# A change to a kernel

A Trainium2 kernel in raw Bass. Each change is traced through the code before it is run; then its result is given, and at the end why.

## The inputs

From the reference program:

~~~python
D_MODEL = 1024
BATCH = 1
SEQ = 512
DEPTH = 2
DEC_BATCH = 8
DEC_SEQ = 1
PAST_LEN = 1024
PAGE_SIZE = 128
ROPE_THETA = 10000.0
LN_EPS = 1e-5
NEG_INF = -1e30
ALPHA = (2 * DEPTH) ** 0.25
BETA = (8 * DEPTH) ** -0.25
N_EVEN = (DEPTH + 1) // 2
N_ODD = DEPTH // 2
WINDOW = 128
SWA_HEADS = 8
SWA_KV_HEADS = 2
SWA_HEAD_DIM = 64
SWA_GROUP = SWA_HEADS // SWA_KV_HEADS
RET_HEADS = 8
RET_DK = 64
RET_DV = 64
RET_CHUNK = 128
SWA_Q_W = SWA_HEADS * SWA_HEAD_DIM
SWA_KV_W = SWA_KV_HEADS * SWA_HEAD_DIM
RET_QK_W = RET_HEADS * RET_DK
RET_V_W = RET_HEADS * RET_DV
EVEN_SPLITS = (SWA_Q_W, SWA_KV_W, SWA_KV_W, RET_QK_W, RET_QK_W, RET_V_W, RET_V_W)
EVEN_IN_W = SWA_Q_W + 2 * SWA_KV_W + 2 * RET_QK_W + 2 * RET_V_W
EVEN_OUT_W = SWA_Q_W + RET_V_W
MLA_HEADS = 8
MLA_Q_RANK = 256
MLA_KV_RANK = 128
MLA_NOPE = 64
MLA_ROPE = 32
MLA_V = 64
MLA_IN_W = MLA_Q_RANK + MLA_KV_RANK + MLA_ROPE
MLA_ROW_W = MLA_KV_RANK + MLA_ROPE
Q_BLOCK = 128
N_MEM = 256
MEM_HEADS = 4
MOE_TOP_K = 2
~~~

The reference program's inputs, by name, type and shape:

~~~text
x_prompt: float32 [1, 512, 1024]
x_sample: float32 [8, 1, 1024]
mem_prompt: float32 [1, 256, 1024]
cache_swa_k: float32 [1, 8, 128, 2, 64]
cache_swa_v: float32 [1, 8, 128, 2, 64]
state_ret: float32 [1, 8, 8, 64, 64]
cache_mla: float32 [1, 80, 128, 160]
page_table: int32 [8, 8]
cache_mem_k: float32 [2, 8, 256, 4, 64]
cache_mem_v: float32 [2, 8, 256, 4, 64]
w_in_even: float32 [1, 1024, 2816]
swa_sink: float32 [1, 8]
ret_gn_g: float32 [1, 512]
ret_gn_b: float32 [1, 512]
w_out_even: float32 [1, 1024, 1024]
w_in_odd: float32 [1, 1024, 416]
mla_q_norm: float32 [1, 256]
mla_kv_norm: float32 [1, 128]
w_uq: float32 [1, 256, 768]
w_uk: float32 [1, 128, 8, 64]
w_uv: float32 [1, 128, 8, 64]
w_out_odd: float32 [1, 512, 1024]
w_mem_q: float32 [2, 1024, 256]
w_mem_k: float32 [2, 1024, 256]
w_mem_v: float32 [2, 1024, 256]
w_mem_o: float32 [2, 256, 1024]
moe_w_group: float32 [2, 1024, 4]
moe_b_group: float32 [2, 4]
moe_w_router: float32 [2, 1024, 16]
moe_b_router: float32 [2, 16]
moe_w_in: float32 [2, 16, 1024, 512]
moe_w_out: float32 [2, 16, 256, 1024]
ln_g: float32 [2, 3, 1024]
ln_b: float32 [2, 3, 1024]
~~~

## The kernel

This version passes the check below. Parts that the changes do not touch are left out, as marked.

~~~python
from contextlib import ExitStack
import numpy as np
import concourse.bass as bass
from concourse import mybir
F32 = mybir.dt.float32
I32 = mybir.dt.int32
U32 = mybir.dt.uint32
ALU = mybir.AluOpType
ACT = mybir.ActivationFunctionType
AX = mybir.AxisListType
P = 128
D = 1024
KD = D // P
SEQ = 512
DB = 8
T = SEQ + DB
HALF = T // 2
NT = 5
ROWS = [128, 128, 128, 128, 8]
# ... lines 20 to 26 left out
ROW_W = 160
# ... lines 28 to 44 left out
LIMITS, TOKENS, UNFILLED, EPSILON, IOTA, OWN, SELECT, HEAD_CHUNK, SAMPLE_OF = 44, 52, 57, 58, 60, 192, 208, 16, 232
LIMIT_OF, FIRST_SLOT, FIRST_OF_BLOCK, DESTS, SMALL = 264, 280, 360, 373, 383
SETS = 5 * NT
def tile_cols(t):
    return slice(t * P, t * P + ROWS[t])
# ... lines 50 to 80 left out
    small = np.zeros((P, SMALL), f)
# ... lines 82 to 98 left out
    row, head = np.arange(P) // 32, np.arange(P) % 32
# ... lines 100 to 108 left out
    before = np.arange(NE)[None, :] < np.arange(NE)[:, None]
# ... lines 110 to 120 left out
MLA_BLOCKS = [(n, h, 2, 128 * (n + 1)) for n in range(4) for h in range(0, 8, 2)]
def sliding_steps(n):
    out = [("S", 0), ("S", 1), ("W", 0)]
    for i in range(n):
# ... lines 125 to 131 stand in the diff
SWA_WEAVE = [[("qr", 1)], [("qr", 2)], [("qr", 3)], [("kr", 0)], [("kr", 1)], [("kr", 2)], [("kr", 3)],
             [("vr", 0)], []]
# ... lines 134 to 140 left out
def keys(text):
    return [tuple(int(w) if w.isdigit() else w for w in word.split(".")) for word in text.split()]
# ... lines 143 to 164 left out
        return (name, l)
    return (*norm_of.get(name, (name, l)), *rest)
# ... lines 167 to 173 stand in the diff
def first_block(e):
    return CAP * e // P
def last_block(e):
    return (CAP * e + CAP - 1) // P
def block_order():
    out = [("X", 0), ("H", 0), ("X", 1)]
    for b in range(BLOCKS_M):
        out += [("H", b + 1)] if b + 1 < BLOCKS_M else []
        out += [("T", b)]
# ... lines 183 to 191 stand in the diff
LAST_ADDS = [(4, 0), (0, 0), (1, 0), (4, 1), (0, 1), (2, 0), (1, 1), (3, 0), (2, 1), (3, 1)]
LAST_DVE = [tuple(int(w) if w.isdigit() else w for w in word.split(".")) for word in
            "s.0 u.0 s.1 f.0 u.1 s.2 f.1 u.2 s.3 f.2 u.3 s.4 f.3 u.4 f.4".split()]
COMBINE_DVE = keys("""a.0 b.0 a.1 n.0 b.1 x.0 a.2 b.2 n.1 a.3 n.2 x.1 b.3 x.2 n.3 r.2 a.4 b.4 x.3 n.4 r.3 x.4 r.4""")
def psum_jobs():
    jobs = []
# ... lines 198 to 203 left out
    for n in range(4):
        jobs += [("retS", n), ("retK", n)] + RET_WEAVE.get(("K", n), [])
        jobs += [("retO", n), ("retU", n)] + RET_WEAVE.get(("U", n), [])
        if n:
# ... lines 208 to 223 stand in the diff
        else:
            jobs += [("rank", 1), ("table", 1)]
# ... lines 226 to 229 left out
def decoder_step(nc, io, outs):
# ... lines 231 to 235 left out
    W = []
    def last_of(key):
        return max(((*key, t) for t in range(NT)), key=lambda k: J[k])
    def piece(name, src, shape, last):
        W.append((name, src, shape, last))
# ... lines 241 to 248 left out
    for l in range(DEPTH):
        if l == 0:
            for i in range(4):
# ... lines 252 to 263 stand in the diff
        piece(("mq", l), io["w_mem_q"][l].rearrange("(p k) n -> p k n", k=KD), (8, 256), last_of(("mq", l)))
        piece(("mo", l), io["w_mem_o"][l].rearrange("(k p) n -> p k n", p=P), (2, 1024), last_of(("y", 3 * l + 1)))
        pieces = []
# ... lines 267 to 292 left out
        before = held.setdefault(slot, [])
# ... lines 294 to 297 left out
    with ExitStack() as ctx:
# ... lines 299 to 302 left out
        PS = ctx.enter_context(nc.psum_tensor("PS", [P, 4, 1024], F32))
        ring = sb("ring", [P, SLOTS, PIECE])
        x = sb("x", [P, NT, D])
        xT = sb("xT", [P, KD, T])
        oT = xT
# ... lines 308 to 314 left out
        small = sb("small", [P, SMALL])
# ... lines 316 to 320 left out
        lnb = sb("lnb", [P, 2, D])
# ... lines 322 to 326 left out
        pbuf = sb("pbuf", [P, 2, 1024])
        pT = sb("pT", [P, 2, 1024])
# ... lines 329 to 334 left out
        st = sb("st", [P, 32])
        bns = sb("bns", [P, 2, 6])
        sums, centre, squares = (bns[:, :, :].rearrange("p a n -> p (a n)")[:, 4 * i:4 * i + 3] for i in range(3))
# ... lines 338 to 341 left out
        at = [0]
        def part(*dims, at0=None):
            n = int(np.prod(dims))
            o = at[0] if at0 is None else at0
            if at0 is None:
                at[0] += n
                assert at[0] <= ARENA, at[0]
            v = arena[:, o:o + n]
            names = "abcde"[:len(dims)]
            if len(dims) > 1:
                v = v.rearrange("p (" + " ".join(names) + ") -> p " + " ".join(names),
                                **{c: d for c, d in zip(names, dims)})
            return v
        qaT = part(4, T)
        kaD = part(2, T)
        qrT = part(4, T)
# ... lines 358 to 368 left out
        S = part(4, 64)
# ... lines 370 to 389 left out
        at[0] = 0
# ... lines 391 to 399 left out
        at[0] = 0
# ... lines 401 to 416 left out
        more = part(NE, STEPS)
# ... lines 418 to 442 left out
        at[0] = 0
# ... lines 444 to 446 left out
        rows = part(NT, ROW_W)
        ckvT = part(T)
        krT4 = part(T)
# ... lines 450 to 457 stand in the diff
        qrS = decay[:, :, :].rearrange("p (a b) (c e) -> p a (b c) e", a=4, e=32)
        qlS = part(DB, 32)
        kvg = cosf[:, 0:P]
        qg = part(2)
        ukT = part(4, P)
        scratch = part(384)
# ... lines 464 to 472 stand in the diff
        ctx_row = part(2, P, at0=1288)
        qr_rep = part(8, P, at0=768)
        pTp = pT[:, :, :].rearrange("p a (g r) -> p a g r", g=NPAGE)
# ... lines 476 to 490 left out
        y_in = [[sem(f"y_in{t}_{c}") for c in range(2)] for t in range(NT)]
# ... lines 492 to 494 left out
        spill_s = [{n: sem(f"spill{l}_{n}") for n in ("weights_in", "xs_in", "pe", "act", "dve", "y_out", "steps", "table_in", "table", "tokens")} for l in range(DEPTH)]
        n_stored = [0]
        def pair(key):
            return PS[:, J[key] % 4, :]
        def full(eng, key):
            n = J[key]
            eng.wait_ge(pair_full[n % 4], n // 4 + 1)
        def free(ins, key):
            ins.then_inc(pair_free[J[key] % 4], 1)
        def taken(eng, key):
            n = J[key]
            eng.wait_ge(pair_free[n % 4], n // 4 + 1)
# ... lines 507 to 511 left out
        def wview(name):
            n = WI[name]
            shape, slot = W[n][2], PLACE[n][0]
            size = int(np.prod(shape))
            if slot < SLOTS:
                v = ring[:, slot, 0:size]
            elif slot < SLOTS + EXTRA_SLOTS:
                at_ = ARENA - (SLOTS + EXTRA_SLOTS - slot) * PIECE
                v = arena[:, at_:at_ + size]
            else:
                at_ = (slot - SLOTS - EXTRA_SLOTS) * PIECE
                v = xT[:, :, :].rearrange("p k n -> p (k n)")[:, at_:at_ + size]
            if len(shape) == 2:
                v = v.rearrange("p (a b) -> p a b", a=shape[0])
            return v
        def landed(eng, name):
            n = WI[name]
            eng.wait_ge(slot_landed[PLACE[n][0]], 16 * (PLACE[n][1] + 1))
# ... lines 530 to 554 left out
        def att_key(kind, step, i):
            return ("mem" + step, int(kind[3]), i) if kind.startswith("mem") else (kind + step, i)
# ... lines 557 to 559 left out
        def _(sp):
# ... lines 561 to 566 left out
            def released(n):
                last = W[n][3]
                if last[0] == "moeH half":
                    sp.wait_ge(s["half_hidden"], BLOCKS_M * last[1] + last[2] + 1)
                else:
                    full(sp, last)
            def load_piece(n):
# ... lines 574 to 581 left out
                elif slot >= SLOTS:
                    for t in (3, 4):
                        full(sp, ("y", 3 * name[1], t))
                    if name[1] == 0 and slot >= under_early_ln:
                        for t in range(NT):
                            wait_normed(sp, 1, t)
                        sp.wait_ge(xs_in[0], 16)
                    sp.wait_ge(s["states_out"], 16 * 2 * (DB + 1))
                    sp.wait_ge(s["stores_out"], 1)
                sp.dma_start(wview(name), src).then_inc(slot_landed[slot], 16)
            def spilled_weights(l, n):
                sem_ = spill_s[l]
                with spilled(sp, l):
                    for slot in range(3):
                        released(max(m for m in range(n) if PLACE[m][0] == slot))
                    for j in range(SPILL):
                        if j:
                            sp.wait_ge(sem_["pe"], PER_SPILL[l][0] * j)
# ... lines 600 to 606 left out
                    sp.wait_ge(sem_["pe"], PER_SPILL[l][0] * SPILL)
                    if l == 0:
                        sp.wait_ge(sem_["y_out"], 16 * SPILL)
            def expert_rows(l):
                for i in range(2):
                    sp.wait_ge(y_out[i], 16 * BLOCKS_M // 2 * (l + 1))
                for t in range(NT):
                    if t >= NT - 2:
                        full(sp, (("memF", 1, 1), ("mkv", 1, 1))[t - NT + 2])
                    for c in range(2):
                        first = c * T + t * P
# ... lines 618 to 624 stand in the diff
                    sp.wait_ge(s["stores_out"], 1)
                    for par in range(2):
                        for b in range(DB):
                            sp.dma_start(ret_s[0, b].rearrange("(j t) k e -> t k j e", t=2)[par],
                                         Ss[par * 64:par * 64 + 64, b, :, :]).then_inc(s["states_out"], 16)
# ... lines 630 to 633 left out
                if l == 0:
                    sp.wait_ge(s["gated_ready"], 5)
# ... lines 636 to 638 left out
            for n in range(len(W)):
# ... lines 640 to 644 left out
                if n == pages_before:
                    sp.wait_ge(s["ptab_in"], 16)
                    sp.wait_ge(s["moe_done"], 1)
# ... lines 648 to 656 left out
            for n, t in enumerate(LAST_TILES):
                dst = y_prompt[0, t * P:t * P + P] if t < 4 else y_sample.rearrange("b s d -> (b s) d")
                if n < NT - 1:
                    sp.wait_ge(s["last_ready"], n + 1)
                    sp.dma_start(dst, x[0:ROWS[t], t, :]).then_inc(s["x_stored"], 16)
                else:
                    for h in range(2):
                        sp.wait_ge(s["last_ready"], n + 1 + h)
                        sp.dma_start(dst[:, 512 * h:512 * h + 512], x[0:ROWS[t], t, 512 * h:512 * h + 512]).then_inc(s["x_stored"], 16)
            sp.wait_ge(s["x_stored"], 16 * (NT + 1))
        @block.gpsimd
        def _(pool):
# ... lines 669 to 682 left out
            def gains(i, t):
                if t == 0:
                    pool.wait_ge(s["ln_in"], 32 * (i + 1))
                    if i % 3 == 1:
                        pool.wait_ge(s["x_out"], 16 * NT * (i // 3 + 1))
                        pool.tensor_scalar(lnb[:, :, :], lnb[:, :, :], ALPHA, None, ALU.mult).then_inc(s["pool_step"], 1)
                        step[0] += 1
                        pool.wait_ge(s["pool_step"], step[0])
                full(pool, ("xT", i, t))
                r = ROWS[t]
                pool.tensor_tensor(x[0:r, t, :], x[0:r, t, :], lnb[0:r, 0, :], ALU.mult).then_inc(s["pool_step"], 1)
                step[0] += 1
                pool.wait_ge(s["pool_step"], step[0])
                pool.tensor_tensor(x[0:r, t, :], x[0:r, t, :], lnb[0:r, 1, :], ALU.add).then_inc(s["x_ready"], 1)
# ... lines 697 to 802 left out
            for n in range(1, 4):
                if n > 1:
                    full(pool, ("retO", n - 1))
                pool.tensor_tensor(qd, qrT[:, :, tile_cols(n)], qdec[:, :, :], ALU.mult).then_inc(s["qd_ready"], 1)
# ... lines 807 to 824 left out
            steps = {"vm": masked_values, "g": lambda n: power(st[0:8, 16:24]), "st": tile_power, "sm": tile_power}
# ... lines 826 to 830 left out
            for l in range(DEPTH):
                if l == 1:
                    for t in range(NT):
                        pool.wait_ge(s["oin_ready"], t + 1)
                        dst = mla_p[0, 0, t * P:t * P + P] if t < 4 else mla_s[0].rearrange("b s r -> (b s) r")
                        pool.dma_start(dst, rows[0:ROWS[t], t, :]).then_inc(s["rows_out"], 16)
# ... lines 837 to 842 stand in the diff
                        if key[0] in ("st", "sm"):
                            steps[key[0]](*key[1:])
                dispatch(l)
                if l == 0:
# ... lines 847 to 851 left out
                    pool.nop().then_inc(s["moe_done"], 1)
            pool.wait_ge(s["stored"], 16 * n_stored[0])
        @block.tensor
        def _(pe):
            def open_(key):
                n = J[key]
                if n >= 4:
                    pe.wait_ge(pair_free[n % 4], n // 4)
                return PS[:, n % 4, :]
            def close(mm, key):
                mm.then_inc(pair_full[J[key] % 4], 1)
            def unread_products(o, n, right=ident):
                for _ in range(n):
                    pe.matmul(o, ident[:, :], right[:, 0:o.shape[1]], start=True, stop=True)
# ... lines 866 to 879 left out
                return {"tile_position": (0, 96)} if q == 3 else {}
            def by_feature(key, lhs, rhs, nk, out_rows=slice(0, P), start=True, last=True):
                o = pair(key)
                for k in range(nk):
                    for h in range(2):
                        mm = pe.matmul(o[out_rows, 512 * h:512 * h + HALF], lhs(k), rhs(k)[:, HALF * h:HALF * h + HALF],
                                       start=(k == 0), stop=(k == nk - 1))
                return mm
            def attention_steps(kind, score, apply):
# ... lines 889 to 905 left out
                def step_o(i):
                    key = att_key(kind, "O", i)
                    o = open_(key)
                    taken(pe, att_key(kind, "T", i))
                    g, w = blocks[i][2:]
                    v = pT[:, (base + i) % 2, :].rearrange("p (c g q) -> p c g q", g=g, q=P)
# ... lines 912 to 918 stand in the diff
            for t in range(NT):
# ... lines 920 to 1001 left out
            def swa_score(i, o, blk):
                n, h0, g, w = blk
# ... lines 1004 to 1010 left out
            def swa_apply(i, o, blk, v):
                n, h0, g, w = blk
# ... lines 1013 to 1018 left out
            def between(n):
                for key in SWA_WEAVE[n]:
                    project(key)
# ... lines 1022 to 1060 left out
            steps = {"kwT": window_keys, "swS": window_scores, "swT": window_probs_back, "swO": window_outputs}
# ... lines 1062 to 1140 left out
                                              **({"tile_position": (96, 0)} if i == 3 else {})))
# ... lines 1142 to 1168 left out
            def out_proj(i, t, pieces, last):
# ... lines 1170 to 1182 left out
                for h in range(2):
                    for n, name in enumerate(pieces):
                        landed(pe, name)
                        w = wview(name)
                        for k in range(2):
                            mm = pe.matmul(o[0:ROWS[t], 512 * h:512 * h + 512], out_part(i, 2 * n + k, t),
                                           w[:, k, 512 * h:512 * h + 512], start=(n == 0 and k == 0),
                                           stop=(n == len(pieces) - 1 and k == 1))
                close(mm, key)
            retention_tail = {"skT": sample_keys, "retG": ret_gated, "sU": state_updates, "sO": state_output, "sOt": state_output_back}
# ... lines 1193 to 1199 stand in the diff
                    taken(pe, ("xT", 3 * l, t))
                    landed(pe, ("mq", l))
                    w = wview(("mq", l))
# ... lines 1203 to 1221 left out
                def score(i, o, blk):
# ... lines 1223 to 1230 left out
                def apply(i, o, blk, v):
# ... lines 1232 to 1236 left out
                def cache_keys(g):
                    key = ("kcT", l, g)
                    o = open_(key)
                    pe.wait_ge(s["kc_in"], 16 * DB * (l + 1))
# ... lines 1241 to 1318 left out
                steps = {**retention_tail, "y": project, "x": lambda t: transpose_x(3 * l, t), "mq": queries, "mqs": sample_queries,
# ... lines 1320 to 1324 left out
            def experts(l):
# ... lines 1326 to 1423 left out
                steps = {"X": step_x, "H": step_h, "T": step_t, "Y": step_y}
# ... lines 1425 to 1499 left out
            def latent_attention():
                def oin_back(t):
# ... lines 1502 to 1508 left out
                def oin(t, halves_of_it=range(2)):
                    key = ("oin", t)
                    if halves_of_it[0] == 0:
                        o = open_(key)
                        if t == 0:
                            unread_products(o[:, 896:1024], 6)
                        taken(pe, ("xT", 2, t))
                    else:
                        o = pair(key)
                    for c in halves_of_it:
                        landed(pe, ("oin", c))
                        for k in range(4):
                            for q, cols in enumerate(LATENT_GROUPS if t == NT - 1 else [slice(0, 416)]):
                                mm = pe.matmul(o[32 * q:32 * q + ROWS[t], 0:cols.stop - cols.start], xT[:, 4 * c + k, tile_cols(t)],
                                               wview(("oin", c))[:, k, cols], start=(c == 0 and k == 0), stop=(c == 1 and k == 3), **quarter(q))
                    if t == 1:
                        taken(pe, ("mkv", 1, 1))
                        mm = keys_back(1, o[:, 512:1024])
                    if halves_of_it[-1] == 1:
                        close(mm, key)
                def latent_keys():
# ... lines 1530 to 1536 left out
                def query_half(j, h):
                    key = ("qn", j)
                    o = pair(key) if h else open_(key)
                    landed(pe, ("uq",))
                    taken(pe, ("oinT", 4 if h else 2))
                    for k in range(2):
                        mm = pe.matmul(o[:, 512 * h:512 * h + HALF], uq[:, k, j * P:j * P + P], cqT[:, k, HALF * h:HALF * h + HALF],
# ... lines 1544 to 1555 stand in the diff
                    o = open_(key)
                    for k in range(2):
                        mm = pe.matmul(o[0:ROWS[t], 0:256], cqT[:, k, tile_cols(t)], uq[:, k, 512:768],
                                       start=(k == 0), stop=(k == 1))
                    close(mm, key)
# ... lines 1561 to 1568 stand in the diff
                            mm = pe.transpose(o[:, c * P:c * P + P], qr_tok[:, t % 2, c * P:c * P + P], ident[:, :])
                    else:
# ... lines 1571 to 1598 stand in the diff
                                       start=False, stop=True, **({"tile_position": (b, 0)} if b == 96 else {}))
# ... lines 1600 to 1609 stand in the diff
                    key = ("pkT", g)
                    o = open_(key)
# ... lines 1612 to 1614 left out
                wide = lambda r0: {"tile_position": (0, 96)} if r0 == 96 else {}
# ... lines 1616 to 1678 left out
                steps = {"pcT": page_latents, "pS": lambda i: open_(("pS", i)), "row": page_scores, "pT": page_probs,
                         "pTn": new_probs, "pO": page_outputs, "pOt": outputs_back}
# ... lines 1681 to 1695 stand in the diff
            memory_stage(1)
            experts(1)
        CHUNKS = [(("qa", j), qaT[:, j, :]) for j in range(4)] + [(("ka",), None)]
        CHUNKS += [(("qr", j), qrT[:, j, :]) for j in range(4)] + [(("kr", j), krT[:, j, :]) for j in range(4)]
        def halves(ap):
            if ap.shape[1] == 1024:
                return ap.rearrange("p (a b) -> p a b", a=2)[:, :, 0:HALF]
            return ap.rearrange("p (a b) -> p a b", a=2)
# ... lines 1704 to 1720 left out
        def _(act):
            def copy(dst, src):
                return act.activation(dst, src, ACT.Copy)
            def take(key, dst, src):
                full(act, key)
                free(copy(dst, src(pair(key)) if callable(src) else src), key)
# ... lines 1727 to 1744 left out
                    take(("xT", i, t), xT[:, :, tile_cols(t)].rearrange("p (a k) q -> p a k q", a=2),
                         lambda o: o.rearrange("p (a n) -> p a n", a=2)[:, :, 0:SHARE * r].rearrange("p a (k q) -> p a k q", k=SHARE))
# ... lines 1747 to 1788 left out
            def take_projected(key):
# ... lines 1790 to 1796 left out
                elif key[0] == "g":
                    full(act, key)
                    g, o = gate_views(*key)
                    act.activation(g, o, ACT.Exp, scale=-1.0).then_inc(s["g_exp"], 1)
                else:
# ... lines 1802 to 1804 left out
                    for i in range(2):
                        g, o = gate_views("vgs", i)
                        act.activation(g, o, ACT.Exp, scale=-1.0).then_inc(s["g_exp"], 1)
            def between(n):
                for key in SWA_WEAVE[n]:
                    take_projected(key)
# ... lines 1811 to 1815 left out
            def attention_steps(kind):
# ... lines 1817 to 1829 left out
                def probs_turned(i):
                    cols = blocks[i][2] * blocks[i][3]
                    take(att_key(kind, "T", i), pT[:, (base + i) % 2, 0:cols], lambda o: o[:, 0:cols])
# ... lines 1833 to 1840 stand in the diff
                    else:
                        take(att_key(kind, "O", i), qmT[:, :, tile_cols(n)],
                             lambda o: o[:, 0:256].rearrange("p (c q) -> p c q", c=2))
                return exps, probs_turned, outputs
            def sliding_attention(between):
# ... lines 1846 to 1850 left out
                for i in range(n):
                    probs_turned(i)
                    if i + 2 < n:
# ... lines 1854 to 1863 stand in the diff
                    probs_turned(i)
                    if i:
                        outputs(i - 1)
                outputs(n - 1)
# ... lines 1868 to 1901 left out
                take(("retG", n), oT[:, 4:8, tile_cols(n)], lambda o: o[:, 0:4 * r].rearrange("p (c q) -> p c q", c=4))
# ... lines 1903 to 1919 left out
            def memory_stage(l):
# ... lines 1921 to 1954 left out
                steps = {"kst": sample_keys, "tg": take_gated, "qs": state_queries,
# ... lines 1956 to 1965 left out
            def experts(l):
# ... lines 1967 to 2007 left out
                steps = {"X": step_x, "H": step_h, "T": lambda b: None, "Y": step_y}
# ... lines 2009 to 2013 left out
                with spilled(act, l):
# ... lines 2015 to 2019 left out
                    for j in range(SPILL):
# ... lines 2021 to 2023 left out
                        act.activation(PS[:, 1, 512:768], PS[:, 1, 0:256], ACT.Exp, scale=-1.0).then_inc(sem_["act"], 1)
# ... lines 2025 to 2028 left out
            def latent_attention():
# ... lines 2030 to 2057 left out
                    row_root(2, t, t)
                act.activation(st[0:1, 26:27], small[0:1, EPSILON:EPSILON + 1], ACT.Sqrt)
# ... lines 2060 to 2088 stand in the diff
                    if b >= 6:
                        full(act, ("pS", 0))
                    take(("pcT", b), turned_pages[b], lambda o: o)
# ... lines 2092 to 2099 left out
                steps = {"pcT": page_latents, "exp": page_exps,
# ... lines 2101 to 2103 left out
                for key in PAGE_ACT:
                    steps[key[0]](*key[1:])
# ... lines 2106 to 2116 stand in the diff
            latent_attention()
            memory_stage(1)
# ... lines 2119 to 2123 left out
        def _(dve):
            steps = [0]
            def link(ins):
                ins.then_inc(s["vec_step"], 1)
                steps[0] += 1
                dve.wait_ge(s["vec_step"], steps[0])
# ... lines 2130 to 2161 left out
            def between(n):
                for key in SWA_WEAVE[n]:
                    if key[0] in ("qr", "kr"):
                        rotate_chunk((5 if key[0] == "qr" else 9) + key[1])
            for i in range(6):
                rotate_chunk(i)
            def attention_steps(kind):
                base = A0[kind]
                blocks = BLOCKS[kind]
                def maxima(i):
                    n = base + i
                    m = n % 2
                    t, h0, g, w = blocks[i]
# ... lines 2175 to 2203 left out
            def sliding_attention(between):
# ... lines 2205 to 2211 left out
                for i in range(n):
                    if i + 2 < n:
# ... lines 2214 to 2220 stand in the diff
                for i in range(n):
# ... lines 2222 to 2228 stand in the diff
                full(dve, key)
# ... lines 2230 to 2233 left out
                dve.tensor_tensor(st[:, 2:4], sink, st[:, 0:2], ALU.subtract).then_inc(s["row_neg"], 1)
# ... lines 2235 to 2240 left out
            def memory_row_maxima(l):
# ... lines 2242 to 2244 left out
                dve.tensor_scalar(st[:, 26:28], st[:, 24:26], -SCALE["mem0"], None, ALU.mult).then_inc(s["row_neg"], 1)
# ... lines 2246 to 2369 left out
            def residual(i, t):
                r = ROWS[t]
                xt = x[0:r, t, :]
# ... lines 2373 to 2405 left out
            def memory_stage(l):
# ... lines 2407 to 2414 left out
                def gains(t):
                    xt = x[0:ROWS[t], t, :]
                    full(dve, ("xT", 3 * l, t))
                    dve.wait_ge(normed[t], 3 * l + 1)
                    dve.wait_ge(s["ln_in"], 32 * (3 * l + 1))
                    rows_of = lnb if l else early_ln
                    link(dve.tensor_tensor(xt, xt, rows_of[0:ROWS[t], 0, :], ALU.mult))
                    link(dve.tensor_tensor(xt, xt, rows_of[0:ROWS[t], 1, :], ALU.add))
# ... lines 2423 to 2603 left out
                    ins.then_inc(sem_["steps"], 1)
                    done[0] += 1
                    dve.wait_ge(sem_["steps"], done[0])
# ... lines 2607 to 2633 left out
            def experts(l):
# ... lines 2635 to 2677 left out
                with spilled(dve, l):
# ... lines 2679 to 2685 left out
                    for j in range(SPILL):
# ... lines 2687 to 2694 left out
                        if l:
                            tokens_of(spill_hot, 2 + j, sem_["dve"])
                            steps_s[0] += 1
                            for t in range(NT):
                                dve.wait_ge(sem_["pe"], per * j + 5 + t)
                                xt = x[0:ROWS[t], t, :]
                                dve.tensor_tensor(xt, PS[0:ROWS[t], t % 4, :], xt, ALU.add).then_inc(sem_["dve"], 1)
                                steps_s[0] += 1
            def latent_attention():
                dve.memset(qlS, 0.0)
                dve.memset(qrS, 0.0).then_inc(s["qrS_zero"], 1)
                def rotate(t):
                    key = ("qrope", t)
                    r = ROWS[t]
                    full(dve, key)
                    if t:
                        dve.wait_ge(s["qrtok_ready"], t)
                    o = pair(key)[0:r, 0:256].rearrange("p (h e) -> p h e", h=8)
                    tab = rope_t[0:r, t, :].unsqueeze(1)
                    q = qr_tok[0:r, t % 2, :].rearrange("p (h e) -> p h e", h=8)
                    u = scratch[0:r, 0:256].rearrange("p (h e) -> p h e", h=8)
                    dve.tensor_tensor(q, o, tab[:, :, 0:32].to_broadcast([r, 8, 32]), ALU.mult)
                    dve.tensor_tensor(u[:, :, 0:16], o[:, :, 16:32], tab[:, :, 32:48].to_broadcast([r, 8, 16]), ALU.mult)
                    free(dve.tensor_tensor(u[:, :, 16:32], o[:, :, 0:16], tab[:, :, 48:64].to_broadcast([r, 8, 16]), ALU.mult), key)
                    taken(dve, key)
                    if t < 4:
                        dve.tensor_tensor(q, q, u, ALU.add).then_inc(s["qrtok_ready"], 1)
                    else:
                        link(dve.tensor_tensor(q, q, u, ALU.add))
                        dve.tensor_copy(qr_rep[0:8, :, :].rearrange("p h (a e) -> p h a e", a=4),
                                        q.unsqueeze(2).to_broadcast([8, 8, 4, 32])).then_inc(s["qrtok_ready"], 1)
                def take(key, dst, src):
# ... lines 2727 to 2751 stand in the diff
                    own = small[:, OWN + 8 * i:OWN + 8 * i + 8]
# ... lines 2753 to 2755 left out
                def page_maxima(i):
# ... lines 2757 to 2761 left out
                    dve.tensor_scalar(st[:, 26:27], st[:, 24:25], -SCALE["mla"], None, ALU.mult).then_inc(s["row_neg"], 1)
                def page_scale(i):
# ... lines 2764 to 2766 left out
                    dve.tensor_scalar(srow[i], srow[i], st[:, 30:31], None, ALU.mult).then_inc(s["row_probs"], 1)
# ... lines 2768 to 2803 left out
    arrays, io = {}, {}
# ... lines 2805 to 2818 left out
        io[name] = nc.dram_tensor(f"in_{name}_dram", a.shape, _mybir.dt.from_np(a.dtype), kind="ExternalInput").ap()
# ... lines 2820 to 2824 left out
~~~

## The check

Each version is built for the chip and then run in the instruction-level simulator with its race detector on. The run must end, and the outputs must be finite and agree with the reference within bounds. A version can fail by a data race, a semaphore race, a deadlock, NaN or inf, wrong values, a read of memory that it has not written, or a refusal by the build. The simulator fills memory that was never written with NaN and refuses most reads of bytes that still belong to an earlier tile.

## Change 1, to the kernel above

~~~diff
--- before.py
+++ after.py
@@ -125,7 +125,7 @@
         out += [("T", i)] + ([("S", i + 2)] if i + 2 < n else []) + [("W", i + 1), ("O", i)]
     return out
 def latent_steps(n):
-    out = [("S", 0), ("S", 1)]
+    out = [("S", 0), ("S", 1), ("samples", 0)]
     for i in range(n):
         out += ([("S", i + 2)] if i + 2 < n else []) + [("T", i)] + ([("O", i - 1)] if i else [])
     return out + [("O", n - 1)]
@@ -167,7 +167,6 @@
 PAGE_PE = keys("""pcT.0 pcT.1 pcT.2 pcT.3 pcT.4 pS.0 pcT.5 row.0 pcT.6 pcT.7 pS.1 row.1 pT.0 pTn.0 pT.1 pTn.1 pO.0 pO.1 pOt""")
 PAGE_ACT = keys("""pcT.1 pcT.3 pcT.5 pcT.6 exp.0 exp.1 pT.0 pTn.0 pT.1 pTn.1 pO.0 pO.1""")
 PAGE_DVE = keys("""pcT.0 pcT.2 pcT.4 max.0 pcT.7 scale.0 max.1 scale.1""")
-GAIN_BLOCKS = 6
 SP_REQUESTS = 5
 def block_experts(b):
     return [(4 * b + q) // 3 for q in range(4)]
@@ -183,9 +182,13 @@
         out += [("X", b + 2)] if b + 2 < BLOCKS_M else []
         out += [("Y", b)]
     return out
-LATENT_ACT = keys("""xT.0 sq.1 sq.2 mkV xT.1 sq.3 oin.0 xT.2 oin.1 xT.3 sq.4 oinT.0 oin.2 xT.4 oinT.1 oin.3 oinT.2 oin.4 ukT oinT.3 oinT.4""")
+LATENT_ACT = keys("""xT.0 sq.1 sq.2 mkV xT.1 sq.3 oin.0 xT.2 oin.1 xT.3 sq.4 oinT.0 oin.2 xT.4 oinT.1 oin.3 oinT.2 oin.4 ukT oinT.3 oinT.4
+                       qn.1 qn.3 kn.1 qrT.0 vt.0 qrT.1 vt.1 qrT.2 qrT.3""")
 LATENT_PE = [("xT", 2, 0), ("oin", 0), ("xT", 2, 1), ("oi2", 0), ("xT", 2, 2), ("oin", 1), ("xT", 2, 3), ("oinT", 0), ("oin", 2), ("xT", 2, 4), ("oinT", 1),
-             ("oin", 3), ("oinT", 2), ("oin", 4), ("ukT",), ("qn", 0), ("oinT", 3), ("qn", 1), ("oinT", 4)]
+             ("oin", 3), ("oinT", 2), ("oin", 4), ("ukT",), ("qn", 0), ("oinT", 3), ("kn", 0), ("oinT", 4), ("qn", 1)]
+LATENT_JOBS = [key for key in LATENT_PE if key[0] != "oi2" and key not in (("qn", 0), ("oinT", 3), ("kn", 0), ("oinT", 4), ("qn", 1))]
+LATENT_JOBS += [("oinT", 3), ("qn", 0), ("oinT", 4), ("kn", 0), ("qn", 1)]
+LATENT_QUERIES = keys("""qn.2 qn.3 qrope.0 kn.1 qrope.1 qrT.0 vt.0 qrope.2 qrT.1 vt.1 qrope.3 qrT.2 qrope.4 qrT.3""")
 LATENT_GROUPS = [slice(0, P), slice(P, 2 * P), slice(2 * P, 3 * P), slice(3 * P, 416)]
 LATENT_ROWS = {2: [0], 3: [1], 4: [2, 3, 4]}
 LAST_TILES = [4, 0, 1, 2, 3]
@@ -208,16 +211,11 @@
             jobs += [("retG", n - 1)]
     for l in range(DEPTH):
         if l == 1:
-            jobs += [("mkv", 1, 0), ("mkv", 1, 1)] + [key for key in LATENT_PE if key[0] != "oi2"]
-            jobs += [("qn", j) for j in (2, 3)]
-            jobs += [("qrope", 0)]
-            jobs += [("ql", h) for h in range(8)]
-            for t in range(NT):
-                jobs += ([("qrope", t)] if t else []) + ([("qrT", t - 1)] if t else [])
-            jobs += [("qrT", 4)]
-            jobs += [("mla" + s, i) for s, i in latent_steps(len(MLA_BLOCKS))]
+            jobs += [("mkv", 1, 0), ("mkv", 1, 1)] + LATENT_JOBS + LATENT_QUERIES
+            for s, i in latent_steps(len(MLA_BLOCKS)):
+                jobs += [("ql",), ("qrT", 4)] if s == "samples" else [("mla" + s, i)]
             jobs += [("pkT", 0), ("pkT", 1), ("pN",)] + [key for key in PAGE_PE if key[0] != "row"]
-            jobs += [("uv", j) for j in range(4)]
+            jobs += [("uv",)]
         jobs += [memory_job(l, *key) for key in MEM_PE[l] if key[0] not in ("ms2", "mqs", "mOs") and (key[0] != "rt" or key == ("rt", 0))]
         if l == 0:
             jobs += [("rank", 0), ("table", 0)]
@@ -252,12 +250,12 @@
                 piece(("out", l, i), io["w_out_even"][0, 256 * i:256 * i + 256].rearrange("(k p) n -> p k n", p=P),
                       (2, 1024), last_of(("y", 0)))
         else:
-            piece(("uk",), io["w_uk"][0].rearrange("c h n -> c (h n)"), (512,), ("ukT",))
+            piece(("uk",), io["w_uk"][0].rearrange("c h n -> c (h n)"), (512,), ("kn", 1))
             for i in range(2):
                 piece(("oin", i), io["w_in_odd"][0].rearrange("(p k) n -> p k n", k=KD)[:, 4 * i:4 * i + 4, :],
                       (4, 416), ("oin", 4))
             piece(("uq",), io["w_uq_split"].rearrange("(k p) n -> p k n", p=P), (2, 768), ("qrope", 4))
-            piece(("uv",), io["w_uv"][0].rearrange("c h n -> c (h n)"), (512,), ("uv", 3))
+            piece(("uv",), io["w_uv"][0].rearrange("c h n -> c (h n)"), (512,), ("uv",))
             for i in range(2):
                 piece(("out", l, i), io["w_out_odd"][0, 256 * i:256 * i + 256].rearrange("(k p) n -> p k n", p=P),
                       (2, 1024), last_of(("y", 3)))
@@ -450,8 +448,9 @@
         qn_at = at[0]
         assert qn_at == 3648
         qnT = part(4, T)
-        q_lat = part(8, T)
-        ctxT = q_lat
+        knT = part(4, SEQ)
+        natr = part(2 * D)
+        ctx_s = part(8, DB)
         qr_tok = part(2, 256)
         qr_at = at[0]
         qrT2 = part(2, T)
@@ -464,9 +463,10 @@
         tmpm = part(64)
         nat = part(64, P)
         x_flat = xT[:, :, :].rearrange("p k n -> p (k n)")
-        natr = x_flat[:, 0:2 * D]
-        turned_pages = [pbuf[:, 0, :], pbuf[:, 1, :], x_flat[:, 2 * D:3 * D], pT[:, 0, :],
-                        x_flat[:, 3 * D:4 * D], pT[:, 1, :], pbuf[:, 0, :], pbuf[:, 1, :]]
+        v_at = 4 * T
+        v_lat = x_flat[:, v_at:v_at + 2 * D].rearrange("p (t n) -> p t n", t=4)
+        turned_pages = [pbuf[:, 0, :], pbuf[:, 1, :], x_flat[:, v_at:v_at + D], pT[:, 0, :],
+                        x_flat[:, v_at + D:v_at + 2 * D], pT[:, 1, :], pbuf[:, 0, :], pbuf[:, 1, :]]
         krp = part(16, P, at0=qn_at)
         srow = [part(1032, at0=0), part(1032, at0=qr_at - 512)]
         pTn = part(2, P, at0=1032)
@@ -618,7 +618,7 @@
                         sp.dma_start(y_of[t][0:ROWS[t], c, :], y_tok[l][first:first + ROWS[t], :]).then_inc(y_in[t][c], 16)
             def memory_cache(l):
                 if l:
-                    full(sp, ("uv", 3))
+                    full(sp, ("uv",))
                     sp.wait_ge(s["rows_out"], 16 * NT)
                 else:
                     full(sp, ("sO",))
@@ -837,6 +837,8 @@
                     full(pool, ("oin", 4))
                     for b in range(SP_REQUESTS, DB):
                         request_pages(pool, b, "late_pages_in")
+                    for t in range(NT):
+                        gains(2, t)
                     pool.wait_ge(s["x_ready"], NT * 2)
                     load_ln(3)
                     for key in MEM_DVE[1]:
@@ -912,7 +914,7 @@
                     close(apply(i, o, blocks[i], v), key)
                 return {"S": step_s, "T": step_t, "O": step_o}
             def attention(kind, score, apply, order, between=None):
-                steps = {**attention_steps(kind, score, apply), "W": between}
+                steps = {**attention_steps(kind, score, apply), "W": between, "samples": between}
                 for st_, i in order:
                     steps[st_](i)
             pe.wait_ge(s["ident_in"], 16)
@@ -1193,7 +1195,7 @@
             def memory_stage(l):
                 pieces = [("out", l, i) for i in range(2 if l else 4)]
                 def project(t):
-                    out_proj(3 * l, t, pieces, ("uv", 3) if l else ("retG", t))
+                    out_proj(3 * l, t, pieces, ("uv",) if l else ("retG", t))
                 def queries(t):
                     key = ("mq", l, t)
                     o = open_(key)
@@ -1544,12 +1546,30 @@
                                        start=(k == 0), stop=(k == 1))
                     if h:
                         close(mm, key)
-                steps = {"xT": transpose_x, "oin": lambda t: oin(t) if t else oin(t, [0]), "oi2": lambda t: oin(t, [1]), "oinT": oin_back, "ukT": latent_keys, "qn": lambda j: query_half(j, 0)}
+                def head_keys(i):
+                    key = ("kn", i)
+                    o = open_(key)
+                    landed(pe, ("uk",))
+                    taken(pe, ("oinT", 3))
+                    for j in range(2):
+                        c = 2 * i + j
+                        mm = pe.matmul(o[:, 512 * j:512 * j + SEQ], wview(("uk",))[:, c * P:c * P + P], ckvT[:, 0:SEQ], start=True, stop=True)
+                    close(mm, key)
+                def head_values(i):
+                    key = ("vt", i)
+                    o = open_(key)
+                    landed(pe, ("uv",))
+                    for j in range(2):
+                        mm = pe.matmul(o[:, 512 * j:512 * j + 512], ckvT[:, tile_cols(2 * i + j)], wview(("uv",))[:, :], start=True, stop=True)
+                    close(mm, key)
+                steps = {"xT": transpose_x, "oin": lambda t: oin(t) if t else oin(t, [0]), "oi2": lambda t: oin(t, [1]), "oinT": oin_back, "ukT": latent_keys, "qn": lambda j: query_half(j, 0),
+                         "kn": head_keys}
                 for key in LATENT_PE:
                     steps[key[0]](*key[1:])
-                for j in range(4):
-                    if j >= 2:
-                        query_half(j, 0)
+                for j in range(2):
+                    query_half(j, 1)
+                def query_chunk(j):
+                    query_half(j, 0)
                     query_half(j, 1)
                 def q_rope(t):
                     key = ("qrope", t)
@@ -1561,8 +1581,6 @@
                 def q_rope_back(t):
                     key = ("qrT", t)
                     o = open_(key)
-                    if t == 4:
-                        unread_products(o[:, 896:1024], 10)
                     pe.wait_ge(s["qrtok_ready"], t + 1)
                     if t < 4:
                         for c in range(2):
@@ -1571,28 +1589,27 @@
                         for h in range(8):
                             mm = pe.transpose(o[:, 8 * h:8 * h + 8], qr_rep[0:8, h, :], ident[0:8, 0:8])
                     close(mm, key)
-                q_rope(0)
-                taken(pe, ("ukT",))
-                taken(pe, ("qn", 2))
-                taken(pe, ("qn", 3))
-                for h in range(8):
-                    key = ("ql", h)
-                    open_(key)
-                    b, c = 64 * (h % 2), h // 2
-                    close(by_feature(key, lambda k: ukT[b:b + 64, c, :], lambda k: qnT[b:b + 64, c, :], 1), key)
-                for t in range(1, NT):
-                    q_rope(t)
-                    q_rope_back(t - 1)
-                q_rope_back(4)
-                unread_products(pair(("qrT", 4))[:, 896:1024], 6)
-                taken(pe, ("qrT", 4))
-                taken(pe, ("ql", 6))
-                taken(pe, ("ql", 7))
+                steps = {"qn": query_chunk, "qrope": q_rope, "qrT": q_rope_back, "kn": head_keys, "vt": head_values}
+                for key in LATENT_QUERIES:
+                    steps[key[0]](*key[1:])
+                def sample_latents(_):
+                    key = ("ql",)
+                    o = open_(key)
+                    taken(pe, ("ukT",))
+                    for h in range(8):
+                        b, c = 64 * (h % 2), h // 2
+                        mm = pe.matmul(o[:, DB * h:DB * h + DB], ukT[b:b + 64, c, :], qnT[b:b + 64, c, 512:520], start=True, stop=True)
+                    close(mm, key)
+                    q_rope_back(4)
+                for key in (("kn", 0), ("kn", 1)) + tuple(("qn", j) for j in range(4)):
+                    taken(pe, key)
                 def score(i, o, blk):
                     n, h0, g, w = blk
                     o = o.rearrange("p (g w) -> p g w", g=g)
+                    taken(pe, ("qrT", n))
                     for h in range(h0, h0 + g):
-                        pe.matmul(o[:, h - h0, 0:w], q_lat[:, h, n * P:n * P + P], ckvT[:, 0:w], start=True, stop=False)
+                        b, c = 64 * (h % 2), h // 2
+                        pe.matmul(o[:, h - h0, 0:w], qnT[b:b + 64, c, n * P:n * P + P], knT[b:b + 64, c, 0:w], start=True, stop=False)
                     for h in range(h0, h0 + g):
                         b, c = 32 * (h % 4), h // 4
                         mm = pe.matmul(o[:, h - h0, 0:w], qrT2[b:b + 32, c, n * P:n * P + P], krT4[b:b + 32, 0:w],
@@ -1600,10 +1617,13 @@
                     return mm
                 def apply(i, o, blk, v):
                     n, h0, g, w = blk
+                    taken(pe, ("vt", n // 2))
                     for c in range(n + 1):
-                        mm = pe.matmul(o[:, 0:g * P], rows[:, c, 0:P], v[:, c, :, :], start=(c == 0), stop=(c == n))
+                        for h in range(h0, h0 + g):
+                            b = 64 * (h % 2)
+                            mm = pe.matmul(o[b:b + 64, 0:P], v_lat[:, c, 64 * h:64 * h + 64], v[:, c, h - h0, :], start=(c == 0), stop=(c == n))
                     return mm
-                attention("mla", score, apply, latent_steps(len(MLA_BLOCKS)))
+                attention("mla", score, apply, latent_steps(len(MLA_BLOCKS)), sample_latents)
                 for signal, count in (("pages_in", SP_REQUESTS), ("late_pages_in", DB - SP_REQUESTS)):
                     pe.wait_ge(s[signal], 16 * 2 * NPAGE * count)
                 for g in range(2):
@@ -1681,15 +1701,12 @@
                 for key in PAGE_PE:
                     steps[key[0]](*key[1:])
                 taken(pe, ("pOt",))
-                landed(pe, ("uv",))
-                for j in range(4):
-                    key = ("uv", j)
-                    open_(key)
-                    for q in range(2):
-                        h = 2 * j + q
-                        mm = by_feature(key, lambda k: wview(("uv",))[:, 64 * h:64 * h + 64], lambda k: ctxT[:, h, :], 1,
-                                        out_rows=slice(64 * q, 64 * q + 64))
-                    close(mm, key)
+                key = ("uv",)
+                o = open_(key)
+                for h in range(8):
+                    b, c = 64 * (h % 2), h // 2
+                    mm = pe.matmul(o[b:b + 64, DB * c:DB * c + DB], wview(("uv",))[:, 64 * h:64 * h + 64], ctx_s[:, h, :], start=True, stop=True)
+                close(mm, key)
             memory_stage(0)
             experts(0)
             latent_attention()
@@ -1833,8 +1850,7 @@
                 def outputs(i):
                     n, h0, g, w = blocks[i]
                     if kind == "mla":
-                        take(att_key(kind, "O", i), ctxT[:, h0:h0 + g, tile_cols(n)],
-                             lambda o: o[:, 0:g * P].rearrange("p (g q) -> p g q", g=g))
+                        take(att_key(kind, "O", i), oT[:, h0 // 2, tile_cols(n)], lambda o: o[:, 0:P])
                     elif kind == "swa":
                         take(att_key(kind, "O", i), o_swa[h0 // 4][:, :, tile_cols(n)],
                              lambda o: o[:, 0:256].rearrange("p (c q) -> p c q", c=2))
@@ -1854,10 +1870,11 @@
                         exps(i + 2)
                     between(i + 1)
                     outputs(i)
-            def latent_blocks():
+            def latent_blocks(samples):
                 exps, probs_turned, outputs = attention_steps("mla")
                 n = len(MLA_BLOCKS)
                 exps(0)
+                samples()
                 for i in range(n):
                     if i + 1 < n:
                         exps(i + 1)
@@ -2060,29 +2077,26 @@
                 take_memory(("mkv", 1, 0))
                 spread(0)
                 steps = {"mkV": lambda: take_memory(("mkv", 1, 1)), "xT": lambda t: take_xT(2, range(t, t + 1)), "sq": spread, "oin": latent_squares, "oinT": back,
-                         "ukT": lambda: take(("ukT",), ukT, lambda o: o[:, 0:512].rearrange("p (c q) -> p c q", c=4))}
+                         "ukT": lambda: take(("ukT",), ukT, lambda o: o[:, 0:512].rearrange("p (c q) -> p c q", c=4)),
+                         "qn": lambda j: take(("qn", j), halves(qnT[:, j, :]), halves),
+                         "kn": lambda i: take(("kn", i), knT[:, 2 * i:2 * i + 2, :], lambda o: o.rearrange("p (c q) -> p c q", c=2)),
+                         "vt": lambda i: take(("vt", i), v_lat[:, 2 * i:2 * i + 2, :], lambda o: o.rearrange("p (t n) -> p t n", t=2)),
+                         "qrT": lambda t: take(("qrT", t), qrT2[:, :, tile_cols(t)], lambda o: o[:, 0:256].rearrange("p (c q) -> p c q", c=2))}
                 for key in LATENT_ACT:
                     if key == ("oinT", 0):
                         act.wait_ge(s["odd_in"], 32)
                     steps[key[0]](*key[1:])
-                act.activation(st[0:1, 26:27], small[0:1, EPSILON:EPSILON + 1], ACT.Exp)
-                act.wait_ge(s["moe_done"], 1)
-                for j in (1, 3):
-                    take(("qn", j), halves(qnT[:, j, :]), halves)
-                for h in (1, 3, 5, 7):
-                    take(("ql", h), halves(q_lat[:, h, :]), halves)
-                for t in range(4):
-                    take(("qrT", t), qrT2[:, :, tile_cols(t)], lambda o: o[:, 0:256].rearrange("p (c q) -> p c q", c=2))
-                taken(act, ("ql", 6))
-                taken(act, ("ql", 7))
-                act.wait_ge(s["qrS_zero"], 1)
-                copy(qlS[:, :, 0:8], q_lat[:, :, 512:520].rearrange("p h b -> p b h"))
-                full(act, ("qrT", 4))
-                for q in range(4):
-                    ins = copy(qrS[32 * q:32 * q + 32, q, :, 0:8], pair(("qrT", 4))[32 * q:32 * q + 32, 0:64].rearrange("p (h b) -> p b h", h=8))
-                free(ins, ("qrT", 4))
-                act.wait_ge(s["moe_done"], 1)
-                latent_blocks()
+                    if key == ("oinT", 4):
+                        act.activation(st[0:1, 26:27], small[0:1, EPSILON:EPSILON + 1], ACT.Exp)
+                        act.wait_ge(s["moe_done"], 1)
+                def samples():
+                    act.wait_ge(s["qrS_zero"], 1)
+                    take(("ql",), qlS[:, :, 0:8], lambda o: o[:, 0:64].rearrange("p (h b) -> p b h", h=8))
+                    full(act, ("qrT", 4))
+                    for q in range(4):
+                        ins = copy(qrS[32 * q:32 * q + 32, q, :, 0:8], pair(("qrT", 4))[32 * q:32 * q + 32, 0:64].rearrange("p (h b) -> p b h", h=8))
+                    free(ins, ("qrT", 4))
+                latent_blocks(samples)
                 for g in range(2):
                     take(("pkT", g), krp[:, 8 * g:8 * g + 8, :], lambda o: o.rearrange("p (c q) -> p c q", c=8))
                 def page_latents(b):
@@ -2106,11 +2120,10 @@
                 key = ("pOt",)
                 full(act, key)
                 for i in range(2):
-                    ins = copy(ctxT[:, :, 512 + 4 * i:516 + 4 * i].rearrange("p h b -> p b h"),
+                    ins = copy(ctx_s[:, :, 4 * i:4 * i + 4].rearrange("p h b -> p b h"),
                                pair(key)[:, i * P:i * P + P].rearrange("p (b h) -> p b h", b=4)[:, :, 0:8])
                 free(ins, key)
-                for j in range(4):
-                    take(("uv", j), halves(oT[:, j, :]), halves)
+                take(("uv",), oT[:, 0:4, 512:520], lambda o: o[:, 0:32].rearrange("p (c b) -> p c b", c=4))
             act.wait_ge(s["lnc_in"], 16 * 2)
             memory_stage(0)
             experts(0)
@@ -2214,7 +2227,7 @@
                         maxima(i + 2)
                         scale(i + 2)
                     between(i + 1)
-            def latent_blocks(between):
+            def latent_blocks():
                 maxima, scale = attention_steps("mla")
                 n = len(MLA_BLOCKS)
                 maxima(0)
@@ -2222,7 +2235,6 @@
                     if i + 1 < n:
                         maxima(i + 1)
                     scale(i)
-                    between(i)
             n_rows = [0]
             def window_rows_softmax():
                 key = ("swS",)
@@ -2727,25 +2739,12 @@
                     full(dve, key)
                     free(dve.tensor_copy(dst, src), key)
                 dve.wait_ge(s["moe_done"], 1)
+                take(("kn", 0), knT[:, 0:2, :], pair(("kn", 0)).rearrange("p (c q) -> p c q", c=2))
                 for j in (0, 2):
                     take(("qn", j), halves(qnT[:, j, :]), halves(pair(("qn", j))))
-                rotate(0)
-                for h in (0, 2, 4, 6):
-                    take(("ql", h), halves(q_lat[:, h, :]), halves(pair(("ql", h))))
-                for t in range(1, NT):
+                for t in range(NT):
                     rotate(t)
-                def gains(i):
-                    if i == GAIN_BLOCKS:
-                        dve.wait_ge(s["ln_in"], 32 * 3)
-                    if i >= GAIN_BLOCKS:
-                        t, c = divmod(i - GAIN_BLOCKS, 2)
-                        xt = x[0:ROWS[t], t, :]
-                        ins = dve.tensor_tensor(xt, xt, lnb[0:ROWS[t], c, :], (ALU.mult, ALU.add)[c])
-                        if c:
-                            ins.then_inc(s["x_ready"], 1)
-                        else:
-                            link(ins)
-                latent_blocks(gains)
+                latent_blocks()
                 key = ("pN",)
                 full(dve, key)
                 for i in range(2):
~~~

### Trace

1. Hunks, in order.
- `latent_steps` gains `("samples", 0)` after S0 and S1.
- `GAIN_BLOCKS` goes.
- New orders `LATENT_ACT`, `LATENT_PE`, `LATENT_JOBS`, `LATENT_QUERIES`. `psum_jobs` gets `kn`, `vt`, a single `ql` and a single `uv`.
- Release keys: `uk` by `("kn", 1)`, `uv` by `("uv",)`.
- Arena: `q_lat` (8·520) becomes `knT`, `natr`, `ctx_s`. `v_lat` takes columns 2080 to 4127 of `x_flat`, shared with turned pages 2 and 4.
- SP and `project` wait on `("uv",)`. Pool runs `gains(2, t)`.
- PE: `head_keys`, `head_values`, `sample_latents`, new `score`, new `apply`, one `uv` job.
- ACT: new takes, `samples`, MLA outputs straight into `oT`.
- DVE: takes `kn 0`, loses `gains` and the `ql` takes.

2. Space and shapes. 2048 + 2048 + 64 = 4160 floats, equal to 8·520, so later `part` offsets stay. `v_lat` ends at 2080 + 2048 = 4128, within 8·520 = 4160. The `kn` and `vt` matmuls write 512 fp32 columns each, one bank apiece. The operands of `score` and `sample_latents` both start at partition `b`, 0 or 64. The shapes are legal.

3. Job order. Numbering from `mkv.1.0` as 0 (the pair is the number mod 4, up to an offset): xT0 2, oin0 3, xT1 4, xT2 5, oin1 6, xT3 7, oinT0 8, oin2 9, xT4 10, oinT1 11, oin3 12, oinT2 13, oin4 14, ukT 15, oinT3 16, qn0 17, oinT4 18, kn0 19, qn1 20, qn2 21, qn3 22, qrope0 23, kn1 24, qrope1 25, qrT0 26, vt0 27, qrope2 28, qrT1 29, vt1 30, qrope3 31, qrT2 32, qrope4 33, qrT3 34, S0 35, S1 36, ql 37, qrT4 38.
PE opens 17 before 16 and 19 before 18. These are different pairs, and each pair still sees its jobs in rising order. Opening n needs n−4 freed: 17 needs oinT2, 16 needs oin3, 19 needs ukT, 18 needs oin4, 20 needs oinT3. ACT takes oinT2, ukT and oinT3 in an order PE can feed. The lines that free `oin` are left out.

4. Can the late close of `qn0` deadlock? `qn0` closes only in `for j in range(2): query_half(j, 1)`, after `taken(pe, ("oinT", 4))`. PE closes kn0 earlier, and DVE takes kn0, then qn0, then qn2. Job 21 needs qn0 freed, which DVE does once kn0 and qn0 are closed. Job 23 needs kn0; job 24 needs qn1, taken by ACT after oinT.4; job 25 needs qn2. ACT's tail order is 20, 22, 24, 26, 27, 29, 30, 32, 34, rising. `rotate(t)` frees 23, 25, 28, 31, 33, rising. S0 needs 31 and S1 needs 32; `ql` needs 33 and qrT4 needs 34. ACT runs `exps(0)`, `samples()`, `exps(1)`; S2 (39) needs S0 freed and T0 (40) needs S1 freed. No cycle appears in the printed waits.

5. Reads of the new buffers.
- `knT` and `qnT`: PE passes `taken(pe, key)` for both `kn` and all four `qn` before `attention`.
- `qrT2`: `taken(pe, ("qrT", n))` in `score`.
- `v_lat`: `taken(pe, ("vt", n // 2))`. For n = 2 or 3 this names vt1, and the earlier blocks already waited on vt0.
- `ckvT` in `head_keys`: `taken(pe, ("oinT", 3))`, with ACT taking oinT0 to oinT3 in order.
- `v_lat` over `xT` chunks 4 to 7: the last `oin` read is job 14, and ACT writes only after `full` of job 27.
- `qr_tok` slot reuse: `rotate(2)` waits on `full` of qrope2 (28), which PE closes after qrT0 (26). The Trainium skill, TensorE page, states that matmuls complete in program order.
Each read has its wait.

6. `gains(2, t)` on Pool. It waits `ln_in >= 96` and `full(pool, ("xT", 2, t))`, and adds 5 to `x_ready` as the removed DVE block did. The following `x_ready >= NT * 2` is met at once. Whether `load_ln(3)` waits for these reads of `lnb` lies in left-out lines.

7. `sample_latents`. All eight matmuls write `o[:, DB * h:DB * h + DB]`, columns 0 to 63 of one bank, all 128 partitions. The contraction rows alternate: `b` is 0 for h = 0, 64 for h = 1, 0 for h = 2, up to 64 for h = 7. No wait stands between them. The old `ql` jobs gave each head its own pair.
Do consecutive writes come from different row tiles into one bank? They do. The Trainium skill, PSUM page, says that different row tiles may not reach one bank at the same time and that software must synchronise them; the result is a collision error. No printed line separates h from h + 1. In `score`, the view `p (g w)` with g = 2 puts the b = 0 and b = 64 matmuls in different banks, columns 0 and 512. Its rope pair also alternates banks, so that loop keeps neighbours apart. Only `ql` carries the conflict.

8. New `apply`. Head h0 writes partitions 0 to 63 and head h0 + 1 writes 64 to 127, columns 0 to 127 of one bank, both with `start=(c == 0)`. Does the second start clear the first group's bits? By the same PSUM page, a first matmul clears bits only in the quadrants it writes. Quadrants 0–1 and 2–3 are therefore independent. For n = 3, c = 0 overwrites and c = 1 to 3 accumulate for each head. The sums are right.

9. Outputs and `uv`. ACT writes `oT[:, h0 // 2, tile_cols(n)]`, chunks 0 to 3, below column 2080, clear of `v_lat`. The `uv` job uses the full 128 contraction rows with `start=True, stop=True` each, so cleared bits do no harm. Its `landed` was passed in `head_values`, and the piece is released by `("uv",)`. `ctx_s` is written before `free(ins, key)` of `pOt`, which PE awaits. Turned pages 2 and 4 overwrite `v_lat` only after `pcT` jobs, which PE closes after the last O. `natr` now lies in the arena, filled by page DMAs after `moe_done` and `full(pool, ("oin", 4))`; what else uses those bytes at that time is left out.

10. Weighing. The waits close without a cycle, the space is unchanged and the accumulation holds. The one fault that the printed lines show is step 7: eight unsynchronised matmuls from alternating row tiles into one PSUM bank, issued that way on every schedule, early in the latent attention. The `lnb` reload and the `natr` bytes rest on unseen lines and rank below it. The forecast is a PSUM bank conflict reported as a data race in `sample_latents`.

Verdict before the run: it fails with a data race (chance of passing: 24 in 100).

### Result

The version failed with a data race.

~~~text
PsumBankConflict: PSUM bank conflict (core 0): PE WRITE(PS) and the earlier PE WRITE(PS) both use PSUM bank 0, partitions 0-31, and nothing orders them: the earlier instruction is PE instruction #2296 and engine PE is only synchronized with PE instructions through #2285. PSUM collision: two Tensor Engine matmuls from different row tiles (stationary operands at SBUF partitions 0 and 64, tiling mode 64x128) write the same PSUM bank quadrant (partitions 0-127 and 0-127) without ordering. The PE array runs different row tiles of one tiling mode concurrently; on trn2 this is NRT error 1004 (PSUM_COLLISION) at 4 or more fp32 columns per matmul and silently wrong sums at 1-2 columns.
Prior Instruction I-6574 :  PE Matmult wait:S[pair_free2]>=51 out=[dt.float32@PS_set:[[4096, 128], [1, 8]]] in=[dt.float32@arena_set+4160:[[20928, 64], [1, 8]], dt.float32@arena_set+11698:[[20928, 64], [1, 128]]] start_tensor_calc=True stop_tensor_calc=True tile_size=(64, 128) tile_position=(0, 0) 
Current Instruction I-6575 :  PE Matmult out=[dt.float32@PS_set+8:[[4096, 128], [1, 8]]] in=[dt.float32@arena_set+1343552:[[20928, 64], [1, 8]], dt.float32@arena_set+1351090:[[20928, 64], [1, 128]]] start_tensor_calc=True stop_tensor_calc=True tile_size=(64, 128) tile_position=(64, 0) 
~~~

## Trying a fix

Step 7 already found this fault. The message's instructions I-6574 and I-6575 are heads 0 and 1 of `sample_latents`: stationary partitions 0 and 64, mode 64x128, outputs at `PS_set` and `PS_set+8` in bank 0. Odd heads need the pair's other bank, and ACT's reading must follow.

~~~diff
--- before.py
+++ after.py
@@ -1599,5 +1599,6 @@
                     for h in range(8):
                         b, c = 64 * (h % 2), h // 2
-                        mm = pe.matmul(o[:, DB * h:DB * h + DB], ukT[b:b + 64, c, :], qnT[b:b + 64, c, 512:520], start=True, stop=True)
+                        at_ = 512 * (h % 2) + DB * c
+                        mm = pe.matmul(o[:, at_:at_ + DB], ukT[b:b + 64, c, :], qnT[b:b + 64, c, 512:520], start=True, stop=True)
                     close(mm, key)
                     q_rope_back(4)
@@ -2092,5 +2093,6 @@
                 def samples():
                     act.wait_ge(s["qrS_zero"], 1)
-                    take(("ql",), qlS[:, :, 0:8], lambda o: o[:, 0:64].rearrange("p (h b) -> p b h", h=8))
+                    take(("ql",), qlS[:, :, 0:8].rearrange("p b (c r) -> p b c r", r=2),
+                         lambda o: o.rearrange("p (r w) -> p r w", r=2)[:, :, 0:4 * DB].rearrange("p r (c b) -> p b c r", c=4))
                     full(act, ("qrT", 4))
                     for q in range(4):
~~~

Each bank now receives four matmuls from one row tile: even heads from partition 0, odd heads from 64. ACT maps column 512r + 8c + b to head 2c + r, so `qlS` keeps its order, in three free dimensions. The wait counts and space stay. The risk is hidden behind this stop: `score` adds a 32-row rope product to a bank written from a 64-row tile, and the `lnb` reload and `natr` bytes rest on left-out lines. Passing is somewhat more likely than failing. Chance of passing: 69 in 100.

The patched version passed the check.

The run confirms that the patched version passes the whole check; it was not run on a chip. The patch cures the fault: even heads write one bank and odd heads the other, and no wait is added. It keeps the single `ql` job and ACT's single `take`, so it gives up no part of the change. The forecast's risks in `score`, the `lnb` reload and the `natr` bytes brought no message. The `lnb` reload does not rest on left-out lines alone: `pool.wait_ge(s["x_ready"], NT * 2)` is printed before `load_ln(3)`, and the last add of each `gains(2, t)` increments `x_ready` when it completes.

## Why change 1 failed

The rule that decides the case comes from the Trainium skill, PSUM page: different row tiles may not reach one bank at the same time, and software must order them. Before the change each head had its own `ql` job, and successive jobs take different pairs, so neighbouring heads never wrote one bank.

A chip would be harmed too: each matmul writes 8 fp32 columns, and that page gives error 1004 from 4 columns up.

The trace in hindsight. Step 7 decided it, and its pair h = 0 and h = 1 is the one reported. Its sentence that the old `ql` jobs gave each head its own pair is too strong: eight jobs shared four pairs, so heads 0 and 4, for example, used the same pair. Step 2 gives the operand starts of `score` as 0 or 64, which leaves out its rope product, whose operands start at 0, 32, 64 or 96.

Step 6 is wrong that the wait for `x_ready >= NT * 2` is met at once. Before the change this wait held `load_ln(3)` behind the DVE's gains. The same five increments now come from Pool's own adds, so it holds Pool until the last of them has completed its read of `lnb`. Only the other increments of `x_ready` lie in left-out lines.

Steps 3 and 9 rested on left-out lines: the freeing of `oin` and the other users of the `natr` bytes. The patched version changes neither and passes, so the check finds no fault there.

To carry over. When matmuls whose operands cover only 32 or 64 rows are packed into one PSUM job, list for each its operand start partition and its output bank and quadrants. Writes from different row tiles of one tiling mode into the same bank and quadrant must be moved apart or ordered, even where their columns are disjoint.
